# A change to a kernel

A Trainium2 kernel in raw Bass for eight cores. Each change is traced through the code before it is run; then its result is given, and at the end why.

## The inputs

From the reference program:

~~~python
D_MODEL = 1024
BATCH = 8
SEQ = 4096
DEPTH = 1
CONV_CH = 1024
CONV_WIDTH = 31
ATTN_GROUPS = ((128, 1), (512, 4), (2048, 16))
HEADS_PER_GROUP = 8
HEAD_DIM = 64
N_ATTN_HEADS = HEADS_PER_GROUP * len(ATTN_GROUPS)
ATTN_WIDTH = N_ATTN_HEADS * HEAD_DIM
SLOT_WIDTH = HEADS_PER_GROUP * HEAD_DIM
N_BRANCH = 2
D_FF = 2816
FFN_CONV_WIDTH = 3
RMS_EPS = 1e-6
LN_EPS = 1e-5
MASK_VALUE = -1e30
SPLIT_SIZES = (CONV_CH, CONV_CH, ATTN_WIDTH, ATTN_WIDTH, ATTN_WIDTH)
IN_WIDTH = sum(SPLIT_SIZES) + N_BRANCH * D_MODEL
def setup_inputs(seed: int = 0) -> dict:
    key = jax.random.key(seed)
    ks = jax.random.split(key, 17)
    f32 = jnp.float32
    def nrm(k, shape, scale):
        return jax.random.normal(k, shape, f32) * scale
    return {
        "x": jax.random.normal(ks[0], (BATCH, SEQ, D_MODEL), f32),
        "norm_mix_g": 1.0 + nrm(ks[1], (DEPTH, D_MODEL), 0.05),
        "w_in": nrm(ks[2], (DEPTH, D_MODEL, IN_WIDTH), D_MODEL ** -0.5),
        "b_gate": nrm(ks[3], (DEPTH, N_BRANCH * D_MODEL), 0.01),
        "conv_dw_w": nrm(ks[4], (DEPTH, CONV_WIDTH, CONV_CH), CONV_WIDTH ** -0.5),
        "conv_dw_b": nrm(ks[5], (DEPTH, CONV_CH), 0.01),
        "conv_ln_g": 1.0 + nrm(ks[6], (DEPTH, CONV_CH), 0.05),
        "conv_ln_b": nrm(ks[7], (DEPTH, CONV_CH), 0.01),
        "w_conv_out": nrm(ks[8], (DEPTH, CONV_CH, D_MODEL), CONV_CH ** -0.5),
        "w_attn_out": nrm(ks[9], (DEPTH, SLOT_WIDTH, D_MODEL), SLOT_WIDTH ** -0.5),
        "w_out": nrm(ks[10], (DEPTH, D_MODEL, D_MODEL), D_MODEL ** -0.5),
        "norm_ffn_g": 1.0 + nrm(ks[11], (DEPTH, D_MODEL), 0.05),
        "w_up": nrm(ks[12], (DEPTH, D_MODEL, 2 * D_FF), D_MODEL ** -0.5),
        "ffn_dw_w": nrm(ks[13], (DEPTH, FFN_CONV_WIDTH, 2 * D_FF), FFN_CONV_WIDTH ** -0.5),
        "ffn_dw_b": nrm(ks[14], (DEPTH, 2 * D_FF), 0.01),
        "w_down": nrm(ks[15], (DEPTH, D_FF, D_MODEL), D_FF ** -0.5),
        "norm_final_g": 1.0 + nrm(ks[16], (D_MODEL,), 0.05),
    }
~~~

## The kernel

This version passes the check below. Parts that the changes do not touch are left out, as marked.

~~~python
from contextlib import ExitStack
import numpy as np
import concourse.bass as bass
import concourse.mybir as mybir
from concourse.bass_utils import run_bass_kernel_spmd
F32 = mybir.dt.float32
BF16 = mybir.dt.bfloat16
I32 = mybir.dt.int32
AF = mybir.ActivationFunctionType
ALU = mybir.AluOpType
S_LEN = 4096
D = 1024
NCORES = 8
GROUPS = ((1, 4096), (4, 1024), (16, 256))
VROW = 24 * 65
V_G1, V_BGA, V_BGB, V_LNG, V_LNB, V_G2, V_FB, V_FW, V_N = 0, 8, 16, 24, 32, 40, 48, 92, 224
def cap(base, dims):
    return bass.AP(tensor=base.tensor, offset=base.offset, ap=[list(base.ap[0])] + [list(d) for d in dims])
def dap(t, offset, dims):
    return bass.AP(tensor=t, offset=offset, ap=[list(d) for d in dims])
def mm_group(e, out, pairs):
    n = len(pairs)
    ins = None
    for i, (lhsT, rhs) in enumerate(pairs):
        ins = e.matmul(out, lhsT=lhsT, rhs=rhs, start=(i == 0), stop=(i == n - 1))
    return ins
def build():
    nc = bass.Bass("TRN2", target_bir_lowering=False)
    def din(name, shape):
        return nc.dram_tensor(name, list(shape), F32, kind="ExternalInput")
# ... lines 31 to 47 left out
    out_d = nc.dram_tensor("out", [S_LEN, D], F32, kind="ExternalOutput").ap()
    y_scr = nc.dram_tensor("y_scr", [S_LEN, 1024], BF16, kind="Internal")
    wp_scr = nc.dram_tensor("wp_scr", [1024, 64], BF16, kind="Internal")
    mA_scr = nc.dram_tensor("mA_scr", [1024, S_LEN], BF16, kind="Internal")
    v_scr = nc.dram_tensor("v_scr", [S_LEN, VROW], BF16, kind="Internal")
    attn_scr = nc.dram_tensor("attn_scr", [512, S_LEN], BF16, kind="Internal")
    h_scr = nc.dram_tensor("h_scr", [S_LEN, D], F32, kind="Internal")
    act_scr = nc.dram_tensor("act_scr", [2816, S_LEN], BF16, kind="Internal")
    top = ExitStack()
    with top:
        cnt = [0]
        def sb(st, name, shape, dt):
            cnt[0] += 1
            return st.enter_context(nc.sbuf_tensor("t%d_%s" % (cnt[0], name), list(shape), dt))
        def sem(name):
            return top.enter_context(nc.semaphore(name))
        def sem_list(name, n):
            return [sem("%s%d" % (name, i)) for i in range(n)]
        ps = top.enter_context(nc.psum_tensor("ps", [128, 4096], F32))
        psb = ps.bitcast(BF16)
        def bank(k):
            return ps[:, k * 512:(k + 1) * 512]
# ... lines 70 to 76 left out
        DW = sb(top, "DW", [128, 448], F32)
        VW = sb(top, "VW", [128, 448], F32)
        def vcol(c, n=1):
            return vecs[:, c:c + n]
        def tr8(e, src, tb):
            ins = None
            for kc in range(8):
                ins = e.transpose(psb[:, tb * 1024 + kc * 128: tb * 1024 + (kc + 1) * 128],
                                  src[:, kc * 128:(kc + 1) * 128], ident[:])
            return ins
        def norm_to_uT(e, i, tb, gcol):
            return e.tensor_tensor(out=uT[:, :, i * 128:(i + 1) * 128],
                                   in0=cap(psb[:, tb * 1024: tb * 1024 + 1], [[128, 8], [1, 128]]),
                                   in1=cap(vcol(gcol), [[1, 8], [0, 128]]), op=ALU.mult)
        stW1 = ExitStack()
        wco = sb(stW1, "wco", [128, 8, 1024], BF16)
        wgA = sb(stW1, "wgA", [128, 8, 1024], BF16)
        wco_in, wgA_in = sem("wco_in"), sem("wgA_in")
        v_out = sem_list("v_out", 2)
        with ExitStack() as st:
            z = [sb(st, "z%d" % i, [128, 32, 512], BF16) for i in range(2)]
            w01 = [wgA, wco]
            with ExitStack() as st1:
                iot = sb(st1, "iot", [128, 448], I32)
                xt = [sb(st1, "xt%d" % i, [128, D], F32) for i in range(4)]
                junk = sb(st1, "junk", [128, D], BF16)
                xs = [sb(st1, "xs%d" % i, [128, D], BF16) for i in range(2)]
            zT = [sb(st, "zT%d" % i, [128, 8, 130], BF16) for i in range(2)]
            Wb = [sb(st, "Wb%d" % i, [128, 8, 4, 64], BF16) for i in range(2)]
            ys = [sb(st, "ys%d" % i, [128, 32, 128], BF16) for i in range(2)]
            wv2 = sb(st, "wv2", [128, 8, 512], BF16)
# ... lines 108 to 111 left out
            rstd = [sb(st, "rstd%d" % i, [128, 1], F32) for i in range(2)]
            A_, G_, TR_, T1_, Y_, VB_ = (0, 1), (2, 3), (4, 5), (4, 5), (6, 7), (0, 1, 2, 3)
            vecs_in, consts, iota_p, ident_v = sem("vecs_in"), sem("consts"), sem("iota_p"), sem("ident_v")
            x_in = sem_list("x_in", 4)
            sq_a, std_p, rstd_p, xs_p, tr_t, uT_v = (sem("r0_sq_a"), sem("r0_std_p"), sem("r0_rstd_p"),
                                                     sem("r0_xs_p"), sem("r0_tr_t"), sem("r0_uT_v"))
            w0_in, w1_in, wv01_in, wv2_in, wp_in = sem("w0_in"), sem("w1_in"), sem_list("wv01_in", 4), sem("wv2_in"), sem("wp_in")
            cb_in, wb_in, y_out = sem_list("cb_in", 2), sem_list("wb_in", 2), sem_list("y_out", 2)
            a_t, g_t, t1_t, y_t, v_t = sem("a_t"), sem("g_t"), sem("t1_t"), sem("y_t"), sem("v_t")
            sg_a, zT_a, v1_a, v2_a = sem("sg_a"), sem("zT_a"), sem("v1_a"), sem("v2_a")
            z_v, y_v, v0_v = sem("z_v"), sem("y_v"), sem("v0_v")
            zero_p, vset_p, vset2_p = sem("zero_p"), sem("vset_p"), sem("vset2_p")
            v2_out = sem_list("v2_out", 2)
            wv01 = z[1][:, 0:16, :]
            vt01 = [cap(z[1][:, 16 + 3 * i, 0:1], [[65, 16], [1, 65]]) for i in range(2)]
            vt2 = [cap(z[0][:, 2 * i, 0:1], [[65, 8], [1, 65]]) for i in range(2)]
            def w_ap(hf, kc, is_g):
                return w01[hf][:, kc, is_g * 512:(is_g + 1) * 512]
            def wv_ap(kc, n):
                return wv2[:, kc, :] if n == 2 else wv01[:, 2 * kc + n, :]
            def u_tile(kc, r):
                return cap(uT[:, kc, r:r + 1], [[32, 128]])
            def v_psum(u):
                bk = VB_[u % 4]
                return cap(ps[:, bk * 512: bk * 512 + 1], [[64, 8], [1, 64]])
            with nc.Block() as blk:
                @blk.sync
                def _(e):
                    def v01_store(i):
                        e.wait_ge(v0_v, i + 1)
                        e.wait_ge(v1_a, i + 1)
                        e.dma_start(out=dap(v_scr, i * 128 * VROW, [[VROW, 128], [65, 16], [1, 65]]),
                                    in_=vt01[i % 2]).then_inc(v_out[i % 2], 16)
                    def v2_store(i):
                        e.wait_ge(v2_a, i + 1)
                        e.dma_start(out=dap(v_scr, i * 128 * VROW + 16 * 65, [[VROW, 128], [65, 8], [1, 65]]),
                                    in_=vt2[i % 2]).then_inc(v2_out[i % 2], 16)
                    e.dma_start(out=vecs[:], in_=vecs_d).then_inc(vecs_in, 16)
                    for i in range(32):
                        if i >= 4:
                            e.wait_ge(xs_p, i - 3)
                            e.wait_ge(sq_a, i - 3)
                        e.dma_start(out=xt[i % 4][:], in_=x_d[i * 128:(i + 1) * 128, :]).then_inc(x_in[i % 4], 16)
                        if i >= 4:
                            v01_store(i - 4)
                    for i in range(28, 32):
                        v01_store(i)
                    def bands(k):
                        if k >= 2:
                            e.wait_ge(y_t, 2 * (k - 1))
                        for c in range(4):
                            o = (32 * k + c) * 64
                            e.dma_start(out=Wb[k % 2][c:64:4, :, c, 0:48],
                                        in_=dap(wp_scr, o, [[1, 16], [256, 8], [1, 48]])).then_inc(wb_in[k % 2], 16)
                            e.dma_start(out=Wb[k % 2][64 + c:128:4, :, c, 0:32],
                                        in_=dap(wp_scr, o + 16, [[1, 16], [256, 8], [1, 32]])).then_inc(wb_in[k % 2], 16)
                            e.dma_start(out=Wb[k % 2][64 + c:128:4, :, c, 48:64],
                                        in_=dap(wp_scr, o, [[1, 16], [256, 8], [1, 16]])).then_inc(wb_in[k % 2], 16)
                    def y_store(ck):
                        e.wait_ge(y_v, 8 * (ck + 1))
                        e.dma_start(out=dap(y_scr, ck * 128, [[32 * D, 128], [D, 32], [1, 128]]),
                                    in_=ys[ck % 2][:]).then_inc(y_out[ck % 2], 16)
# ... lines 174 to 177 left out
                        if k >= 17:
                            v2_store(2 * (k - 17))
                            v2_store(2 * (k - 17) + 1)
                        if k + 1 < 32:
                            bands(k + 1)
                        if k >= 5 and k % 4 == 1:
                            y_store(k // 4 - 1)
                    v2_store(30)
                    v2_store(31)
                    y_store(7)
                    for b in range(2):
                        e.wait_ge(y_out[b], 64)
                        e.wait_ge(v_out[b], 256)
                        e.wait_ge(v2_out[b], 256)
                    e.wait_ge(wco_in, 32)
                    e.wait_ge(wgA_in, 32)
                @blk.gpsimd
                def _(e):
                    for q in range(4):
                        e.dma_start(out=cap(wv01[:, 4 * q:4 * q + 1, 0:1], [[1, 2048]]),
                                    in_=dap(w_v_d.tensor, 2 * q * 1536, [[8 * 1536, 128], [1536, 2], [1, 1024]])
                                    ).then_inc(wv01_in[q], 16)
                    e.memset(cap(z[1][:, 16, 0:1], [[1, 2576]]), 1.0).then_inc(vset_p, 1)
                    e.iota(iot[:, 0:128], [[-1, 128]], base=0, channel_multiplier=1).then_inc(iota_p, 1)
                    e.wait_ge(ident_v, 2)
                    e.iota(iot[:], [[-1, 448]], base=192, channel_multiplier=1).then_inc(iota_p, 1)
                    e.wait_ge(consts, 3)
                    for i in range(32):
                        j = i % 2
                        e.wait_ge(sq_a, i + 1)
                        if i >= 2:
                            e.wait_ge(rstd_p, i - 1)
                        e.tensor_scalar(out=std[j][:], in0=ssq[j][:], scalar1=1.0 / D, scalar2=1e-6, op0=ALU.mult,
                                        op1=ALU.add).then_inc(std_p, 1)
                        e.wait_ge(std_p, i + 1)
# ... lines 213 to 232 left out
                    for b in range(2):
                        e.memset(Wb[b][:], 0.0).then_inc(zero_p, 1)
                        e.memset(cap(zT[b][:, 0, 0:1], [[130, 8], [129, 2]]), 0.0).then_inc(zero_p, 1)
                    def bias(q):
                        if q >= 2:
                            e.wait_ge(y_v, 16 * (q - 1))
                        e.dma_start(out=cbias[q % 2][:], in_=dap(cb_d.tensor, q * 256, [[0, 128], [1, 256]])).then_inc(cb_in[q % 2], 16)
                    bias(0)
                    bias(1)
                    e.wait_ge(a_t, 32)
                    e.wait_ge(g_t, 32)
                    for q in range(2):
                        e.dma_start(out=wgA[:, 4 * q:4 * q + 4], in_=w_gA_d[:, 4 * q:4 * q + 4]).then_inc(wgA_in, 16)
                    e.wait_ge(t1_t, 16)
                    e.memset(cap(z[0][:, 0, 0:1], [[1, 2048]]), 1.0).then_inc(vset2_p, 1)
                    e.wait_ge(a_t, 64)
                    e.wait_ge(g_t, 64)
                    for q in range(2):
                        e.dma_start(out=wco[:, 4 * q:4 * q + 4], in_=w_co_d[:, 4 * q:4 * q + 4]).then_inc(wco_in, 16)
                    bias(2)
                    bias(3)
                @blk.tensor
                def _(e):
                    def norm_tr(i):
                        e.wait_ge(xs_p, i + 1)
                        if i >= 2:
                            e.wait_ge(uT_v, i - 1)
                        tr8(e, xs[i % 2], TR_[i % 2]).then_inc(tr_t, 1)
                    def glu(hf, r):
# ... lines 262 to 267 left out
                        else:
                            e.wait_ge(v0_v, 32)
                            e.wait_ge(v1_a, 32)
                        mm_group(e, bank(A_[n % 2]), [(u_tile(kc, r), w_ap(hf, kc, 0)) for kc in range(8)]).then_inc(a_t, 1)
                        if n >= 2:
                            e.wait_ge(sg_a, n - 1)
                        mm_group(e, bank(G_[n % 2]), [(u_tile(kc, r), w_ap(hf, kc, 1)) for kc in range(8)]).then_inc(g_t, 1)
                    def to_phase(k):
                        if k % 16 == 0:
                            e.wait_ge(z_v, 32 * (k // 16 + 1))
                        if k == 0:
                            e.wait_ge(uT_v, 32)
                        if k >= 2:
                            e.wait_ge(zT_a, k - 1)
                        for g in range(8):
                            o = 8 * (k % 16) + g
                            ins = e.transpose(psb[:, T1_[k % 2] * 1024 + g * 128: T1_[k % 2] * 1024 + (g + 1) * 128],
                                              cap(z[k // 16][:, 0, o:o + 1], [[128, 128]]), ident[:])
                        ins.then_inc(t1_t, 1)
                    def conv(k):
# ... lines 288 to 290 left out
                        for jj in range(2):
                            if k >= 1:
                                e.wait_ge(y_v, 2 * (k - 1) + jj + 1)
                            for gi in range(4):
                                g = 4 * jj + gi
                                o = Y_[jj] * 512 + gi * 128
                                e.matmul(ps[:, o:o + 128], lhsT=zT[b][:, g, 1:129], rhs=Wb[b][:, g, :, 0:32],
                                         start=True, stop=False)
                                e.matmul(cap(ps[:, o:o + 1], [[32, 4], [1, 16]]), lhsT=zT[b][:, g, 0:128],
                                         rhs=Wb[b][:, g, :, 32:48], start=False, stop=False)
                                ins = e.matmul(cap(ps[:, o + 16:o + 17], [[32, 4], [1, 16]]), lhsT=zT[b][:, g, 2:130],
                                               rhs=Wb[b][:, g, :, 48:64], start=False, stop=True)
                            ins.then_inc(y_t, 1)
                    def values01(i):
                        for n in range(2):
                            u = 2 * i + n
                            e.wait_ge(uT_v, i + 1)
                            if u >= 4:
                                e.wait_ge(v1_a if n else v0_v, i - 1)
                            for kc in range(8):
                                if u == 0 and kc % 2 == 0:
                                    e.wait_ge(wv01_in[kc // 2], 16)
                                ins = e.matmul(bank(VB_[u % 4]), lhsT=uT[:, kc, i * 128:(i + 1) * 128], rhs=wv_ap(kc, n),
                                               start=(kc == 0), stop=(kc == 7))
                            ins.then_inc(v_t, 1)
                    def values2(i):
                        if i == 0:
                            e.wait_ge(wv2_in, 16)
                        if i < 4:
                            e.wait_ge(z_v, 64)
                            e.wait_ge(sg_a, 64)
                        else:
                            e.wait_ge(v2_a, i - 3)
                        mm_group(e, bank(VB_[i % 4]), [(uT[:, kc, i * 128:(i + 1) * 128], wv_ap(kc, 2))
                                                       for kc in range(8)]).then_inc(v_t, 1)
# ... lines 326 to 346 left out
                def _(e):
                    def square(i):
                        e.wait_ge(x_in[i % 4], 16 * (i // 4 + 1))
                        if i >= 2:
                            e.wait_ge(std_p, i - 1)
                        if i >= 1:
                            e.wait_ge(sq_a, i)
                        e.activation(out=junk[:], in_=xt[i % 4][:], func=AF.Square, accum_out=ssq[i % 2][:]).then_inc(sq_a, 1)
                    def gate(n):
                        e.wait_ge(g_t, n + 1)
                        if n >= 2:
                            e.wait_ge(z_v, n - 1)
                        e.activation(out=sg[n % 2][:], in_=bank(G_[n % 2]), func=AF.Sigmoid).then_inc(sg_a, 1)
                    def phase_copy(k):
                        e.wait_ge(t1_t, k + 1)
                        if k < 2:
                            e.wait_ge(zero_p, 4)
                        else:
                            e.wait_ge(y_t, 2 * (k - 1))
                        e.activation(out=zT[k % 2][:, :, 1:129],
                                     in_=cap(psb[:, T1_[k % 2] * 1024: T1_[k % 2] * 1024 + 1], [[128, 8], [1, 128]]),
                                     func=AF.Identity).then_inc(zT_a, 1)
                    def v1_evict(i):
                        e.wait_ge(v_t, 2 * i + 2)
                        if i < 2:
                            e.wait_ge(vset_p, 1)
                        else:
                            e.wait_ge(v_out[i % 2], 16 * (i // 2))
                        e.activation(out=vt01[i % 2][:, 8:16, 0:64], in_=v_psum(2 * i + 1), func=AF.Identity).then_inc(v1_a, 1)
                    def v2_evict(i):
                        e.wait_ge(v_t, 64 + i + 1)
                        if i < 2:
                            e.wait_ge(vset2_p, 1)
                        else:
                            e.wait_ge(v2_out[i % 2], 16 * (i // 2))
                        e.activation(out=vt2[i % 2][:, :, 0:64], in_=v_psum(i), func=AF.Identity).then_inc(v2_a, 1)
                    for i in range(35):
                        if i < 32:
                            square(i)
                        if i >= 3:
                            v1_evict(i - 3)
                    for r in range(32):
                        gate(r)
                    for k in range(16):
                        gate(32 + 2 * k)
                        phase_copy(k)
                        gate(32 + 2 * k + 1)
                    for k in range(16, 32):
                        v2_evict(2 * (k - 16))
                        phase_copy(k)
                        v2_evict(2 * (k - 16) + 1)
                @blk.vector
                def _(e):
                    def norm_back(i):
                        e.wait_ge(tr_t, i + 1)
                        norm_to_uT(e, i, TR_[i % 2], V_G1).then_inc(uT_v, 1)
                    def product(hf, r):
                        n = 32 * hf + r
                        if n == 32:
                            for b in range(2):
                                e.wait_ge(v_out[b], 256)
                        e.wait_ge(a_t, n + 1)
                        e.wait_ge(sg_a, n + 1)
                        e.tensor_tensor(out=z[hf][:, 31 - r, :], in0=bank(A_[n % 2]), in1=sg[n % 2][:],
                                        op=ALU.mult).then_inc(z_v, 1)
                    def conv_out(k):
                        ck, q = k // 4, k // 8
                        if k % 8 == 0:
                            e.wait_ge(cb_in[q % 2], 16 * (q // 2 + 1))
                        if k % 4 == 0 and ck >= 2:
                            e.wait_ge(y_out[ck % 2], 16 * (ck // 2))
                        for jj in range(2):
                            c0 = (k % 4) * 32 + jj * 16
                            cq = (k % 8) * 32 + jj * 16
                            e.wait_ge(y_t, 2 * k + jj + 1)
                            e.tensor_tensor(out=ys[ck % 2][:, :, c0:c0 + 16],
                                            in0=cap(ps[:, Y_[jj] * 512: Y_[jj] * 512 + 1], [[1, 32], [32, 16]]),
                                            in1=cap(cbias[q % 2][:, cq:cq + 1], [[0, 32], [1, 16]]),
                                            op=ALU.add).then_inc(y_v, 1)
                    def v0_evict(i):
                        e.wait_ge(v_t, 2 * i + 1)
                        if i < 2:
                            e.wait_ge(vset_p, 1)
                        else:
                            e.wait_ge(v_out[i % 2], 16 * (i // 2))
                        e.tensor_copy(out=vt01[i % 2][:, 0:8, 0:64], in_=v_psum(2 * i)).then_inc(v0_v, 1)
                    e.memset(eps6[:], 1e-6).then_inc(consts, 1)
                    e.memset(eps5[:], 1e-5).then_inc(consts, 1)
                    e.memset(neghalf[:], -0.5).then_inc(consts, 1)
                    e.wait_ge(iota_p, 1)
                    e.tensor_copy(out=DW[:, 0:128], in_=iot[:, 0:128]).then_inc(ident_v, 1)
                    e.wait_ge(ident_v, 1)
                    e.tensor_scalar(out=ident[:], in0=DW[:, 0:128], scalar1=0.0, scalar2=None,
                                    op0=ALU.is_equal).then_inc(ident_v, 1)
                    e.wait_ge(iota_p, 2)
                    e.wait_ge(ident_v, 2)
                    e.tensor_copy(out=DW[:], in_=iot[:]).then_inc(ident_v, 1)
                    e.wait_ge(ident_v, 3)
# ... lines 445 to 465 left out
                    conv_out(31)
        mA_out = sem_list("mA_out", 2)
        with ExitStack() as st:
            yt = [sb(st, "yt%d" % i, [128, 4, 1024], BF16) for i in range(2)]
# ... lines 470 to 477 left out
            T2_, C_, GA_ = (0, 1), (2, 3), (4, 5)
            y_in = sem_list("y_in", 2)
            bs_v, mv_v, tn_v, mA_v = sem("bs_v"), sem("mv_v"), sem("tn_v"), sem("mA_v")
            ve_p, rs_p = sem("ve_p"), sem("rs_p")
            t2_t, c_t, ga_t = sem("t2_t"), sem("c_t"), sem("ga_t")
            silu_a, ga_a = sem("silu_a"), sem("ga_a")
            with nc.Block() as blk:
                @blk.sync
                def _(e):
                    def load(tt):
                        if tt >= 2:
                            e.wait_ge(tn_v, 4 * (tt - 1))
                        e.dma_start(out=yt[tt % 2][:], in_=dap(y_scr, tt * 512 * D, [[D, 128], [128 * D, 4], [1, D]])
                                    ).then_inc(y_in[tt % 2], 16)
# ... lines 492 to 502 left out
                def _(e):
                    for tt in range(8):
                        b = tt % 2
                        e.wait_ge(mv_v, 4 * (tt + 1))
                        if tt >= 2:
                            e.wait_ge(rs_p, tt - 1)
                        e.tensor_scalar(out=ve[b][:], in0=cap(mv[b][:, 0, 1:2], [[2, 4]]), scalar1=1.0, scalar2=1e-5,
                                        op0=ALU.mult, op1=ALU.add).then_inc(ve_p, 1)
                        e.wait_ge(ve_p, tt + 1)
                        if tt >= 2:
                            e.wait_ge(tn_v, 4 * (tt - 1))
                        e.tensor_tensor(out=rs[b][:], in0=ve[b][:], in1=cap(neghalf[:, 0:1], [[0, 4]]),
                                        op=ALU.pow).then_inc(rs_p, 1)
                @blk.tensor
                def _(e):
                    def to_channels(tt, kc):
                        u = 8 * tt + kc
                        if kc == 0:
                            e.wait_ge(tn_v, 4 * (tt + 1))
                        if u >= 2:
                            e.wait_ge(silu_a, u - 1)
                        for j in range(4):
                            o = T2_[u % 2] * 1024 + j * 128
                            ins = e.transpose(psb[:, o:o + 128], tn[tt % 2][:, j, kc * 128:(kc + 1) * 128], ident[:])
                        ins.then_inc(t2_t, 1)
# ... lines 528 to 546 left out
                def _(e):
                    def silu(tt, kc):
                        u = 8 * tt + kc
                        e.wait_ge(t2_t, u + 1)
                        if tt >= 2 and kc == 0:
                            e.wait_ge(c_t, 8 * (tt - 1))
                        e.activation(out=sT[tt % 2][:, kc, :], in_=psb[:, T2_[u % 2] * 1024: T2_[u % 2] * 1024 + 512],
                                     func=AF.Silu, bias=vcol(V_LNB + kc), scale=vcol(V_LNG + kc)).then_inc(silu_a, 1)
                    for kc in range(8):
                        silu(0, kc)
                    for tt in range(8):
                        for dc in range(8):
                            u = 8 * tt + dc
                            e.wait_ge(ga_t, u + 1)
                            if u >= 2:
                                e.wait_ge(mA_v, u - 1)
                            e.activation(out=ga[u % 2][:], in_=bank(GA_[u % 2]), func=AF.Tanh,
                                         bias=bgh[:, dc:dc + 1], scale=0.5).then_inc(ga_a, 1)
                            if tt + 1 < 8:
# ... lines 566 to 581 left out
                    def normalise(tt, j):
                        b = tt % 2
                        if j == 0:
                            e.wait_ge(rs_p, tt + 1)
                            e.wait_ge(mv_v, 4 * (tt + 1))
                            if tt >= 2:
                                e.wait_ge(t2_t, 8 * (tt - 1))
                        e.tensor_scalar(out=tn[b][:, j, :], in0=yt[b][:, j, :], scalar1=mv[b][:, j, 0:1],
                                        scalar2=rs[b][:, j:j + 1], op0=ALU.subtract, op1=ALU.mult).then_inc(tn_v, 1)
# ... lines 591 to 611 left out
        with ExitStack() as st:
# ... lines 613 to 622 left out
            NPT = 4
            NSC = 2
            LAG = 2
# ... lines 626 to 628 left out
            QK_ = (0, 1)
            SBK = ((2, 3), (4, 5))
            OB_ = (6, 7)
            seq = [(p, g) for p in range(4) for g in (2, 1, 0)]
            NSEQ = len(seq)
            def blocks_of(g):
                r, L = GROUPS[g]
                if g == 2:
                    return [(c, j) for c in range(r) for j in range(2)]
                return [(c, kb) for c in range(r) for kb in range(L // 128 + 1)]
# ... lines 639 to 641 left out
            def geom(g, c, kb):
                r, L = GROUPS[g]
                nb = L // 128
                if g == 2:
                    return 128, c * L + 128 * kb, c * L, 256
                if kb == 0:
                    return 64, c * L, c * L, 128
                if kb == nb:
                    return 64, c * L + L - 64, c * L + L - 128, 128
                return 128, c * L + 128 * kb - 64, c * L + 128 * (kb - 1), 256
            def group_end(g, c, kb):
                if g == 2:
                    return c if kb == 1 else None
                if kb >= 2 and kb % 2 == 0:
                    return c * (GROUPS[g][1] // 256) + kb // 2 - 1
                return None
            def e_view(g, j):
                if g == 2:
                    return (256, 192) if j == 0 else (256, 64)
                return (256, 128) if j == 0 else (128, 192)
            wq_in, wk_in, vb_in = sem_list("wq_in", 2), sem_list("wk_in", 2), sem_list("vb_in", 2)
            VBN = []
            vb_total = [0, 0]
# ... lines 665 to 672 left out
            def wait_group(e, ev):
                n, k = divmod(ev, 16)
                if n % 3 == 0:
                    e.wait_ge(o_a, 16 * (n // 3) + k + 1)
                else:
                    e.wait_ge(o_v, 16 * (n - n // 3 - 1) + k + 1)
            def osum_views(g, c, kb, ev):
                r = GROUPS[g][0]
                bk = OB_[ev % 2]
                if g == 2:
                    return cap(osum[0:128, 0, c:c + 1], [[S_LEN, 2], [r, 256]]), bank(bk)
                o = 256 * (kb // 2 - 1) * r + c
                return (cap(osum[0:128, 0, o:o + 1], [[S_LEN, 2], [r, 256]]),
                        cap(ps[0:128, bk * 512: bk * 512 + 1], [[256, 2], [1, 256]]))
            with nc.Block() as blk:
                @blk.gpsimd
                def _(e):
                    for n, (p, g) in enumerate(seq):
                        b = n % 2
                        if n >= 2:
                            e.wait_ge(q_t, 8 * (n - 1))
                        e.dma_start(out=wq[b][:], in_=w_q_d[4 * g + p]).then_inc(wq_in[b], 16)
                        if n >= 2:
                            e.wait_ge(k_t, 8 * (n - 1))
                        e.dma_start(out=wk[b][:], in_=w_k_d[4 * g + p]).then_inc(wk_in[b], 16)
                        if n < 2:
                            e.memset(vb[b][:], 1.0).then_inc(vone_p, 1)
# ... lines 700 to 728 left out
                    def at_store(p):
                        e.wait_ge(at_v, 16 * (p + 1))
                        e.dma_start(out=attn_scr.ap()[p * 128:(p + 1) * 128, :], in_=at[:]).then_inc(at_out, 16)
# ... lines 732 to 754 left out
                    def front(n, g, c, kb, u):
                        b = n % 2
                        KP, koff, qoff, N = geom(g, c, kb)
                        bks = SBK[u % NSC]
                        if u >= NSC:
                            e.wait_ge(p_a, u - NSC + 1)
                        for h in range(2):
                            hp = slice(64 * h, 64 * h + 64)
                            ins = e.matmul(ps[0:KP, bks[h] * 512: bks[h] * 512 + N], lhsT=kT[b][hp, koff:koff + KP],
                                           rhs=qT[b][hp, qoff:qoff + N], start=True, stop=True)
                        ins.then_inc(s_t, 1)
# ... lines 766 to 821 left out
                def _(e):
                    def norm_tile(p, tt):
                        tsl = slice(tt * 512, (tt + 1) * 512)
                        u = 8 * p + tt
                        if u >= 1:
                            e.wait_ge(rq_a, u)
                        e.activation(out=rl[64:128, :, :], in_=osum[64:128, :, tsl], func=AF.Ln).then_inc(rl_a, 1)
                        e.wait_ge(rl_a, u + 1)
                        if u >= 1:
                            e.wait_ge(at_v, 2 * u)
                        e.activation(out=rq[:], in_=rl[64:128, :, :], func=AF.Exp, scale=-1.0).then_inc(rq_a, 1)
                    def table(n, h):
                        p, g = seq[n]
                        r = GROUPS[g][0]
                        slope = 2.0 ** (-(8 * g + 2 * p + h + 1) / 3.0)
                        for j in range(2):
                            N, c0 = e_view(g, j)
                            u = 4 * n + 2 * h + j
                            if u >= 2:
                                e.wait_ge(e_v, u - 1)
                            e.activation(out=Ef[j][:, 0:N], in_=DW[:, c0:c0 + N], func=AF.Exp, scale=-slope * r).then_inc(ef_a, 1)
                    def q_evict(n, tt):
                        r, L = GROUPS[seq[n][1]]
# ... lines 845 to 848 left out
                        else:
                            qo = cap(qT[b][:, tt * ni: tt * ni + 1], [[L, r], [1, ni]])
                            qi = cap(ps[:, QK_[0] * 512: QK_[0] * 512 + 1], [[1, r], [r, ni]])
                        if n >= 2 and tt == 0:
                            e.wait_ge(s_t, B0[n - 1])
                        e.wait_ge(q_t, 8 * n + tt + 1)
                        e.activation(out=qo, in_=qi, func=AF.Identity, scale=0.125).then_inc(q_a, 1)
                    for h in range(2):
                        table(0, h)
                    for tt in range(8):
                        q_evict(0, tt)
                    for n in range(NSEQ):
                        p, g = seq[n]
                        bl = blocks_of(g)
                        for i in range(len(bl) + LAG):
                            if i < len(bl):
# ... lines 865 to 870 left out
                                e.activation(out=cap(pT[u % NPT][0:KP, 0:1], [[N, 2], [1, N]]),
                                             in_=cap(ps[0:KP, bks[0] * 512: bks[0] * 512 + 1], [[512, 2], [1, N]]),
                                             func=AF.Exp).then_inc(p_a, 1)
                            if n + 1 < NSEQ:
                                if i % 4 == 2 and i < 32:
# ... lines 876 to 883 left out
                            if i >= LAG and n % 3 == 0:
                                c, kb = bl[i - LAG]
                                ev = group_end(g, c, kb)
                                if ev is not None:
# ... lines 888 to 891 left out
                                    e.wait_ge(o_t, B0[n] + i - LAG + 1)
                                    e.activation(out=dst, in_=src, func=AF.Identity).then_inc(o_a, 1)
                @blk.vector
                def _(e):
                    def norm_tile(p, tt):
                        tsl = slice(tt * 512, (tt + 1) * 512)
                        e.wait_ge(rq_a, 8 * p + tt + 1)
                        if p >= 1 and tt == 0:
                            e.wait_ge(at_out, 16 * p)
                        for h in range(2):
                            e.tensor_tensor(out=at[64 * h:64 * h + 64, tsl], in0=osum[0:64, h, tsl], in1=rq[:, h, :],
                                            op=ALU.mult).then_inc(at_v, 1)
                    def table(n, h):
                        g = seq[n][1]
                        b = n % 2
                        for j in range(2):
                            N, c0 = e_view(g, j)
                            Et = Ea[b] if j == 0 else Eb[b]
                            e.wait_ge(ef_a, 4 * n + 2 * h + j + 1)
                            e.tensor_tensor(out=Et[:, h, 0:N], in0=Ef[j][:, 0:N], in1=VW[:, c0:c0 + N],
                                            op=ALU.mult).then_inc(e_v, 1)
# ... lines 913 to 968 left out
        with ExitStack() as st:
# ... lines 970 to 984 left out
            AO_, GB_, H_, TB_ = (0, 1), (2, 3), 4, (6, 7)
# ... lines 986 to 994 left out
                    def load_a(tt):
                        b = tt % 2
                        if tt >= 2:
                            e.wait_ge(mg_p, 8 * (tt - 1))
                        e.dma_start(out=mAt[b][:], in_=dap(mA_scr, tt * 512, [[S_LEN, 128], [128 * S_LEN, 8], [1, 512]])
                                    ).then_inc(mA_in[b], 16)
                        if tt >= 2:
                            e.wait_ge(ao_t, 8 * (tt - 1))
                        e.dma_start(out=att[b][:], in_=dap(attn_scr, tt * 512, [[S_LEN, 128], [128 * S_LEN, 4], [1, 512]])
                                    ).then_inc(at_in[b], 16)
                    def load_x(i):
                        if i < 32:
                            e.dma_start(out=xt[i % 2][:], in_=x_d[i * 128:(i + 1) * 128, :]).then_inc(x3_in[i % 2], 16)
# ... lines 1008 to 1029 left out
                    def merge(tt, dc):
                        u = tt * 8 + dc
                        b = tt % 2
                        e.wait_ge(tm_v, u + 1)
                        if dc == 0:
                            e.wait_ge(mA_in[b], 16 * (tt // 2 + 1))
                            if tt >= 2:
                                e.wait_ge(h_t, 4 * (tt - 1))
                        e.tensor_tensor(out=mg[b][:, dc, :], in0=tm[u % 2][:], in1=mAt[b][:, dc, :],
                                        op=ALU.add).then_inc(mg_p, 1)
# ... lines 1040 to 1076 left out
                    def transposes(i):
                        e.wait_ge(xs_v, i + 1)
                        if i >= 2:
                            e.wait_ge(uT_v, i - 1)
                        tr8(e, xs[i % 2], TB_[i % 2]).then_inc(tr_t, 1)
# ... lines 1082 to 1102 left out
                    def gate(u):
                        e.wait_ge(gb_t, u + 1)
                        if u >= 2:
                            e.wait_ge(tm_v, u - 1)
                        e.activation(out=gb[u % 2][:], in_=bank(GB_[u % 2]), func=AF.Tanh,
                                     bias=bgh[:, 8 + u % 8:9 + u % 8], scale=0.5).then_inc(gb_a, 1)
# ... lines 1109 to 1124 left out
                    def gated(u):
                        e.wait_ge(ao_t, u + 1)
                        e.wait_ge(gb_a, u + 1)
                        if u >= 2:
                            e.wait_ge(mg_p, u - 1)
                        e.scalar_tensor_tensor(out=tm[u % 2][:], in0=gb[u % 2][:], scalar=1.0, in1=bank(AO_[u % 2]),
                                               op0=ALU.add, op1=ALU.mult).then_inc(tm_v, 1)
                    def back(i):
                        e.wait_ge(tr_t, i + 1)
                        if i % 4 == 0:
                            e.wait_ge(gb_t, 8 * (i // 4 + 1))
                        norm_to_uT(e, i, TB_[i % 2], V_G2).then_inc(uT_v, 1)
# ... lines 1137 to 1164 left out
        NPRE = 20
        wd_in, act0_in = sem("wd_in"), sem("act0_in")
        ab_out = sem_list("ab_out", 2)
        with ExitStack() as st:
# ... lines 1169 to 1175 left out
            NT = 88
# ... lines 1177 to 1181 left out
            def banks2(b0):
                return ps[:, b0 * 512:(b0 + 2) * 512]
            def conv_cols(T):
                return (0 if T == 0 else 1024 * T - 1), (4096 if T == 3 else 1024 * T + 1023)
            with nc.Block() as blk:
                @blk.gpsimd
                def _(e):
                    for i in range(22):
                        b = i % 2
                        if i >= 2:
                            e.wait_ge(a_t, 4 * (i - 1))
                        e.dma_start(out=wua[b][:], in_=w_ua_d[i]).then_inc(wua_in[b], 16)
                        if i >= 2:
                            e.wait_ge(v_t, 4 * (i - 1))
                        e.dma_start(out=wuv[b][:], in_=w_uv_d[i]).then_inc(wuv_in[b], 16)
                        if i == 2:
                            for q in range(11):
                                e.dma_start(out=wd[:, 2 * q:2 * q + 2], in_=w_d_d[:, 2 * q:2 * q + 2]).then_inc(wd_in, 16)
# ... lines 1200 to 1222 left out
                def _(e):
                    def silu(n):
                        c0, c1 = conv_cols(n % 4)
                        e.wait_ge(ar_v, n + 1)
                        e.activation(out=ca[:, c0:c1], in_=ca[:, c0:c1], func=AF.Silu).then_inc(sa_a, 1)
                    e.wait_ge(zero_v, 2)
                    for n in range(NT):
# ... lines 1230 to 1234 left out
                        if n >= 4:
                            e.wait_ge(ar_v, n - 2)
                        e.activation(out=ua[:, usl], in_=banks2(b0), func=AF.Identity).then_inc(ua_a, 1)
                        if n >= 4:
                            e.wait_ge(ab_v, n - 2)
# ... lines 1240 to 1242 left out
                        if n >= 4:
                            e.wait_ge(vr_v, n - 2)
                        e.activation(out=uv[:, usl], in_=banks2(b0 + 2), func=AF.Identity).then_inc(uv_a, 1)
                        if n >= 4:
                            e.wait_ge(ab_v, n - 2)
# ... lines 1248 to 1254 left out
                    def tap(u, c, i, n, side, done):
                        c0, c1 = conv_cols(n % 4)
                        k = 0 if side == 0 else 2
                        e.scalar_tensor_tensor(out=c[:, c0:c1], in0=u[:, c0 + k:c1 + k], scalar=vcol(V_FW + i * 3 + k),
                                               in1=c[:, c0:c1], op0=ALU.mult, op1=ALU.add).then_inc(done, 1)
                    def product(n):
                        c0, c1 = conv_cols(n % 4)
                        i = n // 4
                        e.wait_ge(sa_a, n + 1)
                        e.wait_ge(vr_v, n + 1)
                        if i >= 1 and n % 2 == 0:
                            e.wait_ge(ab_out[n % 4 // 2], 16 * i)
                        e.tensor_tensor(out=ab[:, c0:c1], in0=ca[:, c0:c1], in1=cv[:, c0:c1],
                                        op=ALU.mult).then_inc(ab_v, 1)
# ... lines 1269 to 1302 left out
        with ExitStack() as st:
# ... lines 1304 to 1316 left out
            with nc.Block() as blk:
# ... lines 1318 to 1332 left out
                    def load_h(i):
                        if i < 32:
                            if i >= 2:
                                e.wait_ge(h2_v, i - 1)
                            e.dma_start(out=ht[i % 2][:], in_=h_scr.ap()[i * 128:(i + 1) * 128, :]).then_inc(ht_in[i % 2], 16)
# ... lines 1338 to 1386 left out
                def _(e):
                    for i in range(32):
                        k = i % 2
                        e.wait_ge(h2_v, i + 1)
                        if i >= 1:
                            e.wait_ge(std_a, i)
                        e.activation(out=junk[:], in_=h2[k][:], func=AF.Square, accum_out=ssq[k][:]).then_inc(sq_a, 1)
                        e.wait_ge(sq_a, i + 1)
                        if i >= 2:
                            e.wait_ge(rstd_v, i - 1)
                        e.activation(out=std[k][:], in_=ssq[k][:], func=AF.Sqrt, bias=eps6[:],
                                     scale=1.0 / D).then_inc(std_a, 1)
# ... lines 1399 to 1403 left out
    def chunked(w):
        n = w.shape[1] // 128
        return np.ascontiguousarray(w.reshape(8, 128, n, 128).transpose(2, 1, 0, 3))
    def rowmaj(w):
        k = w.shape[0] // 128
        return np.ascontiguousarray(w.reshape(k, 128, w.shape[1]).transpose(1, 0, 2))
    def v128(v):
        return np.ascontiguousarray(np.asarray(v, f).reshape(-1, 128).T)
# ... lines 1412 to 1447 left out
def kernel(**inputs):
    x = np.asarray(inputs["x"], np.float32)
    wts = _prep_weights(inputs)
    nc = build()
    in_maps = []
    for c in range(NCORES):
        m = dict(wts)
        m["x"] = np.ascontiguousarray(x[c])
        in_maps.append(m)
    res = run_bass_kernel_spmd(nc, in_maps, core_ids=list(range(NCORES)))
    return np.stack([np.asarray(r["out"], np.float32).reshape(S_LEN, D) for r in res.results], axis=0)
~~~

## The check

Each version is built for the chip and then run in the instruction-level simulator with its race detector on. The run must end, and the outputs must be finite and agree with the reference within bounds. A version can fail by a data race, a semaphore race, a deadlock, NaN or inf, wrong values, a read of memory that it has not written, or a refusal by the build. The simulator fills memory that was never written with NaN and refuses most reads of bytes that still belong to an earlier tile.

## Change 1, to the kernel above

~~~diff
--- before.py
+++ after.py
@@ -92,7 +92,7 @@
         wco = sb(stW1, "wco", [128, 8, 1024], BF16)
         wgA = sb(stW1, "wgA", [128, 8, 1024], BF16)
         wco_in, wgA_in = sem("wco_in"), sem("wgA_in")
-        v_out = sem_list("v_out", 2)
+        v_out = sem_list("v_out", 4)
         with ExitStack() as st:
             z = [sb(st, "z%d" % i, [128, 32, 512], BF16) for i in range(2)]
             w01 = [wgA, wco]
@@ -121,10 +121,10 @@
             sg_a, zT_a, v1_a, v2_a = sem("sg_a"), sem("zT_a"), sem("v1_a"), sem("v2_a")
             z_v, y_v, v0_v = sem("z_v"), sem("y_v"), sem("v0_v")
             zero_p, vset_p, vset2_p = sem("zero_p"), sem("vset_p"), sem("vset2_p")
-            v2_out = sem_list("v2_out", 2)
+            v2_out = sem_list("v2_out", 4)
             wv01 = z[1][:, 0:16, :]
-            vt01 = [cap(z[1][:, 16 + 3 * i, 0:1], [[65, 16], [1, 65]]) for i in range(2)]
-            vt2 = [cap(z[0][:, 2 * i, 0:1], [[65, 8], [1, 65]]) for i in range(2)]
+            vt01 = [cap(z[1][:, 16 + 3 * i, 0:1], [[65, 16], [1, 65]]) for i in range(4)]
+            vt2 = [cap(z[0][:, 2 * i, 0:1], [[65, 8], [1, 65]]) for i in range(4)]
             def w_ap(hf, kc, is_g):
                 return w01[hf][:, kc, is_g * 512:(is_g + 1) * 512]
             def wv_ap(kc, n):
@@ -141,11 +141,11 @@
                         e.wait_ge(v0_v, i + 1)
                         e.wait_ge(v1_a, i + 1)
                         e.dma_start(out=dap(v_scr, i * 128 * VROW, [[VROW, 128], [65, 16], [1, 65]]),
-                                    in_=vt01[i % 2]).then_inc(v_out[i % 2], 16)
+                                    in_=vt01[i % 4]).then_inc(v_out[i % 4], 16)
                     def v2_store(i):
                         e.wait_ge(v2_a, i + 1)
                         e.dma_start(out=dap(v_scr, i * 128 * VROW + 16 * 65, [[VROW, 128], [65, 8], [1, 65]]),
-                                    in_=vt2[i % 2]).then_inc(v2_out[i % 2], 16)
+                                    in_=vt2[i % 4]).then_inc(v2_out[i % 4], 16)
                     e.dma_start(out=vecs[:], in_=vecs_d).then_inc(vecs_in, 16)
                     for i in range(32):
                         if i >= 4:
@@ -187,8 +187,9 @@
                     y_store(7)
                     for b in range(2):
                         e.wait_ge(y_out[b], 64)
-                        e.wait_ge(v_out[b], 256)
-                        e.wait_ge(v2_out[b], 256)
+                    for b in range(4):
+                        e.wait_ge(v_out[b], 128)
+                        e.wait_ge(v2_out[b], 128)
                     e.wait_ge(wco_in, 32)
                     e.wait_ge(wgA_in, 32)
                 @blk.gpsimd
@@ -197,7 +198,7 @@
                         e.dma_start(out=cap(wv01[:, 4 * q:4 * q + 1, 0:1], [[1, 2048]]),
                                     in_=dap(w_v_d.tensor, 2 * q * 1536, [[8 * 1536, 128], [1536, 2], [1, 1024]])
                                     ).then_inc(wv01_in[q], 16)
-                    e.memset(cap(z[1][:, 16, 0:1], [[1, 2576]]), 1.0).then_inc(vset_p, 1)
+                    e.memset(cap(z[1][:, 16, 0:1], [[1, 5632]]), 1.0).then_inc(vset_p, 1)
                     e.iota(iot[:, 0:128], [[-1, 128]], base=0, channel_multiplier=1).then_inc(iota_p, 1)
                     e.wait_ge(ident_v, 2)
                     e.iota(iot[:], [[-1, 448]], base=192, channel_multiplier=1).then_inc(iota_p, 1)
@@ -244,7 +245,7 @@
                     for q in range(2):
                         e.dma_start(out=wgA[:, 4 * q:4 * q + 4], in_=w_gA_d[:, 4 * q:4 * q + 4]).then_inc(wgA_in, 16)
                     e.wait_ge(t1_t, 16)
-                    e.memset(cap(z[0][:, 0, 0:1], [[1, 2048]]), 1.0).then_inc(vset2_p, 1)
+                    e.memset(cap(z[0][:, 0, 0:1], [[1, 4096]]), 1.0).then_inc(vset2_p, 1)
                     e.wait_ge(a_t, 64)
                     e.wait_ge(g_t, 64)
                     for q in range(2):
@@ -368,18 +369,18 @@
                                      func=AF.Identity).then_inc(zT_a, 1)
                     def v1_evict(i):
                         e.wait_ge(v_t, 2 * i + 2)
-                        if i < 2:
+                        if i < 4:
                             e.wait_ge(vset_p, 1)
                         else:
-                            e.wait_ge(v_out[i % 2], 16 * (i // 2))
-                        e.activation(out=vt01[i % 2][:, 8:16, 0:64], in_=v_psum(2 * i + 1), func=AF.Identity).then_inc(v1_a, 1)
+                            e.wait_ge(v_out[i % 4], 16 * (i // 4))
+                        e.activation(out=vt01[i % 4][:, 8:16, 0:64], in_=v_psum(2 * i + 1), func=AF.Identity).then_inc(v1_a, 1)
                     def v2_evict(i):
                         e.wait_ge(v_t, 64 + i + 1)
-                        if i < 2:
+                        if i < 4:
                             e.wait_ge(vset2_p, 1)
                         else:
-                            e.wait_ge(v2_out[i % 2], 16 * (i // 2))
-                        e.activation(out=vt2[i % 2][:, :, 0:64], in_=v_psum(i), func=AF.Identity).then_inc(v2_a, 1)
+                            e.wait_ge(v2_out[i % 4], 16 * (i // 4))
+                        e.activation(out=vt2[i % 4][:, :, 0:64], in_=v_psum(i), func=AF.Identity).then_inc(v2_a, 1)
                     for i in range(35):
                         if i < 32:
                             square(i)
@@ -403,8 +404,8 @@
                     def product(hf, r):
                         n = 32 * hf + r
                         if n == 32:
-                            for b in range(2):
-                                e.wait_ge(v_out[b], 256)
+                            for b in range(4):
+                                e.wait_ge(v_out[b], 128)
                         e.wait_ge(a_t, n + 1)
                         e.wait_ge(sg_a, n + 1)
                         e.tensor_tensor(out=z[hf][:, 31 - r, :], in0=bank(A_[n % 2]), in1=sg[n % 2][:],
@@ -425,11 +426,11 @@
                                             op=ALU.add).then_inc(y_v, 1)
                     def v0_evict(i):
                         e.wait_ge(v_t, 2 * i + 1)
-                        if i < 2:
+                        if i < 4:
                             e.wait_ge(vset_p, 1)
                         else:
-                            e.wait_ge(v_out[i % 2], 16 * (i // 2))
-                        e.tensor_copy(out=vt01[i % 2][:, 0:8, 0:64], in_=v_psum(2 * i)).then_inc(v0_v, 1)
+                            e.wait_ge(v_out[i % 4], 16 * (i // 4))
+                        e.tensor_copy(out=vt01[i % 4][:, 0:8, 0:64], in_=v_psum(2 * i)).then_inc(v0_v, 1)
                     e.memset(eps6[:], 1e-6).then_inc(consts, 1)
                     e.memset(eps5[:], 1e-5).then_inc(consts, 1)
                     e.memset(neghalf[:], -0.5).then_inc(consts, 1)
~~~

### Trace

1. Hunks in order.
 - `v_out` goes from 2 to 4 semaphores.
 - `v2_out` goes from 2 to 4. `vt01` becomes 4 slots in `z[1]` at rows 16 + 3i, and `vt2` becomes 4 slots in `z[0]` at rows 2i.
 - `v01_store` and `v2_store` index slot and semaphore by `i % 4`.
 - The closing waits of the sync queue become 128 on four semaphores of each list.
 - The `z[1]` memset grows from 2576 to 5632 elements.
 - The `z[0]` memset grows from 2048 to 4096.
 - `v1_evict` and `v2_evict` use `i < 4`, `i % 4` and `16 * (i // 4)`.
 - `product` at n == 32 waits for 128 on four `v_out`.
 - `v0_evict` changes as `v1_evict` does.

2. Semaphore totals. 32 stores over 4 slots are 8 per slot, and 8 × 16 = 128. The sync queue's last waits and those of `product` ask for 128 on each of b = 0..3, so both counts are met and not exceeded. The lists add four semaphores in all. The Trainium skill gives 256 per core. The first block's printed names come to about fifty before the change, but later declarations are partly left out, so no full total can be formed. Nothing printed points at the limit.

3. Slot reuse in values 0 and 1. For i = 4, `v0_evict` and `v1_evict` wait `v_out[0]` ≥ 16, which store 0 supplies. For i = 17, slot 1, they wait `v_out[1]` ≥ 64, that is, stores 1, 5, 9 and 13. For i = 31, slot 3, they wait 112, that is, stores 3 through 27. Could a later store's partial increments fill the count? Store i on a slot is issued after `v0_v` ≥ i + 1 and `v1_a` ≥ i + 1, and those evictions waited for the full earlier count, so one DMA per semaphore is in flight. The Trainium skill's DMA page asks for one semaphore per in-flight slot, and that is what stands here.

4. Could the new order lock up? The sync queue issues `v01_store(i - 4)` after loading tile i. Store 0 needs evictions 0, which need only `vset_p` and the matmuls of tile 0. Eviction 4 needs store 0. On the scalar queue, `square(4)` precedes `v1_evict(1)`, and `v1_evict(4)` comes at i = 7. The waits are older than the two-slot ones (four stores back instead of two), so no new cycle appears.

5. PSUM reuse. `values01` waits `v1_a if n else v0_v` ≥ i - 1 for u ≥ 4 and uses `VB_[u % 4]`. Tile i takes banks 0, 1 or 2, 3, last used by tile i - 2, whose eviction makes the count i - 1. `values2` waits `v2_a` ≥ i - 3 on bank i % 4, last used by i - 4. The change leaves these banks alone, and eviction counters still rise in order on one engine each.

6. Slots in `z[1]`. A row is 512 elements. Slot i begins at element (16 + 3i) × 512 and spans 15 × 65 + 65 = 1040. Relative to row 16, the four slots cover 0..1039, 1536..2575, 3072..4111 and 4608..5647. They are 1536 apart, so they do not overlap. The end, row 16 + 5648/512, lies in row 27 and inside the 32 rows. `wv01` holds rows 0 to 15 and is not touched.

7. Who writes every byte of each slot before `v01_store` reads it? `v0_evict` writes `[:, 0:8, 0:64]` and `v1_evict` writes `[:, 8:16, 0:64]`. The 65th column of each of the 16 heads, index 64, comes only from `memset(cap(z[1][:, 16, 0:1], [[1, 5632]]), 1.0)`. The old memset length was 2576, exactly 1536 + 1040, the end of the old second slot. The new one needs 3 × 1536 + 1040 = 5648. It covers relative elements 0..5631.

8. Does the gap of 16 elements, 5632..5647, hit a ones column? In slot 3, head 15 begins at 4608 + 975 = 5583. Its values lie at 5583..5646, and `v1_evict(3)` writes those. Its ones column is element 5647, past the memset's last element 5631. Head 14's ones column is 4608 + 14 × 65 + 64 = 5582, inside the memset. So exactly one element per partition is left out: absolute element 8192 + 5647 = 13839 of `z[1]`, row 27, column 15.

9. Could something else have written it? The other writes of `z[1]` are `wv01` loads (rows 0..15) and `product(1, r)`, which writes row 31 - r. The latter runs only after n == 32, behind the `v_out` waits, and so after store 3. `z` is entered after only longer-lived tensors, so no earlier contents lie there. The printed lines name no other writer; the left-out ones include `glu`, `stats` and `proj_part`, and none of the printed views reach row 27 before then.

10. `v01_store(3)` reads `vt01[3]` as [16][65] on 128 partitions, so its source includes element 13839, never written, on every schedule. The same slot is read again for i = 7, 11, ..., 31. If that read were let through, the NaN would go into `v_scr` for head 15's column 64; whether it goes on to the attention blocks, and whether there the 65th column sums the softmax weights, depends on left-out lines.

11. Slots in `z[0]`. Slot i of `vt2` begins at 1024i and spans 8 × 65 = 520, so the last ends at 3072 + 520 = 3592, under 4096. The memset covers rows 0..7, all ones columns included. It waits `t1_t` ≥ 16, and `to_phase` 0..15 are the readers of `z[0]`, so those are done. `v2_evict` for i < 4 waits `vset2_p`. That closes the second set.

12. Slot reuse in `vt2`: i = 4 waits `v2_out[0]` ≥ 16, and i = 31 waits `v2_out[3]` ≥ 112. The sync queue issues `v2_store` for pair k - 17 at step k. Eviction 4 is needed at scalar step k = 18 and store 0 comes at sync step 17, whose left-out first lines cannot be judged. The dependency is looser than with two slots.

13. Legality. The larger memsets are single contiguous runs on GpSimd in SBUF, and the evictions keep their shapes. No operand changes kind.

14. Weighing: synchronisation, counts and `vt2` hold. The `z[1]` memset is 16 elements short, and the store of the fourth slot reads an element per partition that nothing has written. This is certain on every schedule and is met at store 3, before any consumer. The expected outcome is a failure as a read of unwritten memory, with NaN on the way as the alternative form of the same fault.

Verdict before the run: it reads memory that it has not written, or goes out of bounds (chance of passing: 4 in 100).

### Result

The version read memory that it had not written, or went out of bounds.

~~~text
RuntimeError: Attempt to read data for sbuf tensor t13_z1 (id: 18) accessed memory that's partially uninitialized
~~~

## Trying a fix

Steps 7 to 10 found this fault. The message's t13_z1 is z[1], and "partially uninitialized" fits vt01[3], whose store reads up to relative element 5647 while the memset of 5632 ends at 5631. The memset must cover 3 × 1536 + 1040 = 5648 elements. The z[0] memset of 4096 already passes 3592.

~~~diff
--- before.py
+++ after.py
@@ -199,5 +199,5 @@
                                     in_=dap(w_v_d.tensor, 2 * q * 1536, [[8 * 1536, 128], [1536, 2], [1, 1024]])
                                     ).then_inc(wv01_in[q], 16)
-                    e.memset(cap(z[1][:, 16, 0:1], [[1, 5632]]), 1.0).then_inc(vset_p, 1)
+                    e.memset(cap(z[1][:, 16, 0:1], [[1, 5648]]), 1.0).then_inc(vset_p, 1)
                     e.iota(iot[:, 0:128], [[-1, 128]], base=0, channel_multiplier=1).then_inc(iota_p, 1)
                     e.wait_ge(ident_v, 2)
~~~

With 5648 elements the memset ends exactly at the last ones column of vt01[3], so every byte that v01_store reads has been written. The run stays inside row 27 of 32 in z[1], and vset_p still precedes the first four evictions. The remaining risk is a second fault hidden behind this one, in the four-slot vt2 path or in waits on left-out lines; the counts of 128 and the slot spans argue against it. Chance of passing: 91 in 100.

The patched version passed the check.

The run confirms that the missing ones column was the fault and that no second one lay behind it in the simulator; the patched version was not run on a chip. The patch cures the fault and gives up nothing: all four slots and their semaphores stay.

## Why change 1 failed

The deciding rule, that an unwritten byte may as a rule not be read, is the check's. Before the change, the fill length 2576 = 1536 + 1040 ended exactly at slot 1's last element, so each ones column of both slots was written. On a chip (not run) stale SBUF data would be stored in `v_scr` where a one belongs. The lines that load `v_scr` back are left out.

The trace in hindsight. The forecast before the first run was right. Steps 7 and 8 decided it: the needed length, and then the test of which missing elements are values and which is a ones column. The result agrees with step 9, which could not rule out that an unprinted line writes row 27: none had filled the missing element before the read. Step 10's path of the NaN, where the "65th column sums the softmax weights", rested on left-out lines, and the run stopped before it. Step 2's semaphore total and step 12's order on the sync queue also leaned on left-out lines; the patched version keeps both and passed, which closes them for the simulator.

To carry over. When a ring of padded slots is enlarged, recompute the fill length as the last slot's start plus its full span, and check the last padding element against it. A round number of rows can stop just short of that element.
